# A change to a kernel

A Trainium2 kernel in Tile. Each change is traced through the code before it is run; then its result is given, and at the end why.

## The inputs

From the reference program:

~~~python
D_MODEL = 2048
BATCH = 1
SEQ = 256
DEPTH = 2
D_MIX = D_MODEL
HEAD_DIM = 128
D_ATTN = D_MIX // 2
D_GMLP = D_MIX - D_ATTN
N_HEADS = D_ATTN // HEAD_DIM
GMLP_GROUP = 128
N_GMLP_GROUPS = D_GMLP // GMLP_GROUP
CHUNK = 128
DILATED_PATTERNS = ((128, 1), (512, 4), (2048, 16))
BLK = 64
ROPE_THETA = 10000.0
D_FF = -(-(8 * D_MODEL) // (3 * 256)) * 256
D_IN = 3 * D_ATTN + 2 * D_GMLP
EPS = 1e-6
NEG = -1e30
kernel_name = "hybrid_dilated_attn_gmlp_encoder"
_drawn_inputs = setup_inputs
def setup_inputs(seed: int = 0) -> dict:
    key = jax.random.key(seed)
    ks = jax.random.split(key, 14)
    f32 = jnp.float32
    nrm = lambda k, shape, scale: jax.random.normal(k, shape, f32) * scale
    gain = lambda k, shape: 1.0 + 0.02 * jax.random.normal(k, shape, f32)
    return {
        "x": jax.random.normal(ks[0], (BATCH, SEQ, D_MODEL), f32),
        "norm1_g": gain(ks[1], (DEPTH, D_MODEL)),
        "w_in": nrm(ks[2], (DEPTH, D_MODEL, D_IN), D_MODEL ** -0.5),
        "gmlp_ln_g": gain(ks[3], (DEPTH, D_GMLP)),
        "w_spatial": nrm(ks[4], (DEPTH, N_GMLP_GROUPS, CHUNK, CHUNK), CHUNK ** -0.5),
        "b_spatial": gain(ks[5], (DEPTH, N_GMLP_GROUPS, CHUNK)),
        "mix_norm_attn_g": gain(ks[6], (DEPTH, D_ATTN)),
        "mix_norm_gmlp_g": gain(ks[7], (DEPTH, D_GMLP)),
        "w_out": nrm(ks[8], (DEPTH, D_MIX, D_MODEL), D_MIX ** -0.5),
        "norm2_g": gain(ks[9], (DEPTH, D_MODEL)),
        "w_gate": nrm(ks[10], (DEPTH, D_MODEL, D_FF), D_MODEL ** -0.5),
        "w_up": nrm(ks[11], (DEPTH, D_MODEL, D_FF), D_MODEL ** -0.5),
        "w_down": nrm(ks[12], (DEPTH, D_FF, D_MODEL), D_FF ** -0.5),
        "final_g": gain(ks[13], (D_MODEL,)),
    }
def setup_inputs(seed=0):
    import zlib
    import numpy as np
    out = dict(_drawn_inputs(seed))
    spreads = {}
    factors = {'gmlp_ln_g': 5.87,
     'b_spatial': 5.575,
     'mix_norm_attn_g': 3.695,
     'mix_norm_gmlp_g': 3.834,
     'norm2_g': 3.74,
     'final_g': 2.786}
    for name, (base, spread) in spreads.items():
        noise = np.random.default_rng([zlib.crc32(name.encode()), seed]).standard_normal(out[name].shape)
        drawn = base * np.exp(spread * noise) if base else spread * noise
        out[name] = __import__('jax').numpy.asarray(drawn.astype(out[name].dtype))
    for name, factor in factors.items():
        out[name] = (out[name] * factor).astype(out[name].dtype)
    return out
~~~

## The kernel

This version passes the check below.

~~~python
from contextlib import ExitStack
import concourse.bass as bass
import concourse.tile as tile
from concourse import mybir
from concourse._compat import with_exitstack
from concourse.masks import make_identity
F32 = mybir.dt.float32
F32R = mybir.dt.float32r
AF = mybir.ActivationFunctionType
ALU = mybir.AluOpType
AX = mybir.AxisListType
P = 128
D = 2048
SEQ = 256
DEPTH = 2
NT = SEQ // P
HD = 128
NH = 8
DA = NH * HD
DG = D - DA
NG = DG // P
DFF = 5632
DIN = 3 * DA + 2 * DG
NB = 512
KD = D // P
EPS = 1e-6
NEG = -1e30
SCALE = HD ** -0.5
KR = 4
GC = 2 * KD + 2 * 8
FF_PARTS = (6, 5)
CH = 1024
KCH = {"tok": 2, "feat": 4}
LA_DMA = 2
LA_SPLIT = 3
START = 2
WARM = 4
TAIL = 3
TERMS = ((0, 0), (0, 1), (1, 0))
W_IN = (("q", 0, 0), ("k", 2, 0), ("v", 4, 0), ("q", 1, 1), ("k", 3, 1), ("v", 5, 1),
        ("gv", 8, 0), ("gv", 9, 1), ("u", 6, 0), ("u", 7, 1))
def _units():
    for l in range(DEPTH):
        for what, blk, half in W_IN:
            yield l, "w_in", "tok", 0, KD, blk * NB, what, half
        for what, row, kt in (("oa", 0, NH), ("og", DA, NG)):
            for m in range(KD // 2):
                yield l, "w_out", "feat", row, kt, m * 2 * P, what, m
        j0 = 0
        for i, nj in enumerate(FF_PARTS):
            for m in range(2 * j0, 2 * (j0 + nj)):
                yield l, "w_gate", "feat", 0, KD, m * 2 * P, "gate", m
                yield l, "w_up", "feat", 0, KD, m * 2 * P, "up", m
            form, width = ("feat", 2 * P) if l + 1 < DEPTH else ("tok", NB)
            for m in range(D // width):
                yield l, "w_down", form, j0 * NB, nj * KR, m * width, f"down{i}", m
            j0 += nj
@with_exitstack
def encoder_kernel(ctx: ExitStack, tc: tile.TileContext, x, w, ws, lng, cols, fg, cs, msk, out):
    nc = tc.nc
    PSUM = bass.MemoryType.PSUM
    cpool = ctx.enter_context(tc.tile_pool(name="const", bufs=1))
    xpool = ctx.enter_context(tc.tile_pool(name="x", bufs=5))
    hpool = ctx.enter_context(tc.tile_pool(name="h", bufs=4))
    mpool = ctx.enter_context(tc.tile_pool(name="mf", bufs=6))
    rawp = ctx.enter_context(tc.tile_pool(name="raw", bufs=3))
    hip = ctx.enter_context(tc.tile_pool(name="hi", bufs=4))
    lop = ctx.enter_context(tc.tile_pool(name="lo", bufs=4))
    s4p = ctx.enter_context(tc.tile_pool(name="s4", bufs=4))
    s2p = ctx.enter_context(tc.tile_pool(name="s2", bufs=2))
    smp = ctx.enter_context(tc.tile_pool(name="small", bufs=4))
    mmp = ctx.enter_context(tc.tile_pool(name="mm", bufs=2, space=PSUM))
    sdp = ctx.enter_context(tc.tile_pool(name="sd", bufs=4, space=PSUM))
    ctx.enter_context(tc.manual_schedule())
    ident = cpool.tile([P, P], F32, name="ident")
    make_identity(nc, ident)
    ones = cpool.tile([P, P], F32, name="ones")
    nc.vector.memset(ones, 1.0)
    mhalf = cpool.tile([P, 1], F32, name="mhalf")
    nc.vector.memset(mhalf, -0.5)
    early = cpool.tile([P, 1], F32, name="early")
    nc.scalar.activation(out=early, in_=ones[:, :1], func=AF.Copy)
    warm = sdp.tile([P, P], F32, tag="sd", name="warm")
    for _ in range(WARM):
        nc.tensor.matmul(warm, lhsT=ident, rhs=ident, start=True, stop=True)
    xt = [xpool.tile([P, KR, SEQ], F32, tag="x", name=f"xt_{b}") for b in range(KD // KR)]
    colt = cpool.tile([P, DEPTH * (GC + NG)], F32, name="colt")
    cst = cpool.tile([P, NT, 2, HD], F32, name="cst")
    mskt = cpool.tile([P, NT, SEQ], F32, name="mskt")
    csr = cpool.tile([P, NT, 2, HD], F32, name="csr")
    def load_x(k0, k1):
        b = k0 // KR
        nc.sync.dma_start(out=xt[b][:, k0 - b * KR:k1 - b * KR, :], in_=x[:, k0:k1, :])
    def xpair(m):
        return xt[m // 2][:, 2 * (m % 2):2 * (m % 2) + 2, :]
    def gcol(l, which, k):
        return colt[:, l * GC + {"n1": 0, "a": KD, "g": KD + 8, "n2": KD + 16}[which] + k:][:, 0:1]
    def bcol(l, g):
        c = DEPTH * GC + l * NG + g
        return colt[:, c:c + 1]
    tasks = []
    state = {"slot": 0, "seq": 0}
    def spawn(gen, delay=0, cost=1):
        state["seq"] += 1
        tasks.append([state["slot"] + delay, state["seq"], gen, cost])
    def step(task):
        try:
            n = next(task[2])
            task[0] = state["slot"] + (n or 0)
        except StopIteration:
            tasks.remove(task)
    def run_side(limit=2):
        done = 0
        for task in sorted(tasks, key=lambda z: z[1]):
            if done >= limit:
                break
            if task[0] <= state["slot"]:
                step(task)
                done += task[3]
    def force(cond):
        while not cond():
            assert tasks, "nothing left to run"
            step(min(tasks, key=lambda z: (z[0], z[1])))
    class KTiles:
        def __init__(self, pool, tag, name):
            self.t = pool.tile([P, KR, 2, SEQ], F32R, tag=tag, name=name)
            self.ready = [False] * KR
        def part(self, hl, k, t):
            return self.t[:, k, hl, t * P:(t + 1) * P]
    def put_split(kt, k, src, g):
        hi = kt.t[:, k, 0, :]
        nc.scalar.activation(out=hi, in_=src, func=AF.Copy, scale=g)
        nc.vector.scalar_tensor_tensor(
            out=kt.t[:, k, 1, :], in0=src, scalar=g, in1=hi.bitcast(F32), op0=ALU.mult, op1=ALU.subtract
        )
        kt.ready[k] = True
    def put_split2(kt, k, src):
        hi = kt.t[:, k:k + 2, 0, :]
        nc.scalar.activation(out=hi, in_=src, func=AF.Copy)
        nc.vector.tensor_tensor(out=kt.t[:, k:k + 2, 1, :], in0=src, in1=hi.bitcast(F32), op=ALU.subtract)
        kt.ready[k] = kt.ready[k + 1] = True
    def split_evac(dst, src):
        hi, lo = (dst[:, i].rearrange("p a b -> p (a b)") for i in range(2))
        nc.scalar.activation(out=hi, in_=src, func=AF.Copy)
        nc.vector.tensor_tensor(out=lo, in0=src, in1=hi.bitcast(F32), op=ALU.subtract)
    def transposes(src, k, name):
        ps = sdp.tile([P, 2, NT, P], F32, tag="sd", name=name)
        for j in range(2):
            for t in range(NT):
                nc.tensor.transpose(ps[:, j, t, :], src[:, t, (k + j) * P:(k + j + 1) * P], ident)
        return ps
    def rstd_of(ss, n, name):
        r = smp.tile([P, NT], F32, tag="rstd", name=f"rstd_{name}", bufs=4)
        nc.vector.tensor_scalar(out=r, in0=ss, scalar1=1.0 / n, scalar2=EPS, op0=ALU.mult, op1=ALU.add)
        nc.gpsimd.tensor_tensor(out=r, in0=r, in1=mhalf.to_broadcast([P, NT]), op=ALU.pow)
        return r
    def rstd_over_features(sq, n, name):
        ps = sdp.tile([P, NT], F32, tag="sd", name=f"ss_{name}")
        for t in range(NT):
            nc.tensor.matmul(
                ps[:, t:t + 1], lhsT=sq[:, t * P:(t + 1) * P], rhs=ones[:, :1], start=True, stop=True
            )
        return rstd_of(ps, n, name)
    def to_row(r, name):
        diag = s2p.tile([P, NT, P], F32, tag="sm", name=f"diag_{name}")
        for t in range(NT):
            nc.vector.tensor_scalar(out=diag[:, t, :], in0=ident, scalar1=r[:, t:t + 1], scalar2=None, op0=ALU.mult)
        yield 1
        ps = sdp.tile([P, SEQ], F32, tag="sd", name=f"row_{name}")
        nc.tensor.matmul(ps, lhsT=ones, rhs=diag.rearrange("p t q -> p (t q)"), start=True, stop=True)
        row = smp.tile([P, SEQ], F32, tag="rb", name=f"rb_{name}", bufs=1)
        nc.scalar.activation(out=row, in_=ps, func=AF.Copy)
        return row
    class Norm:
        def __init__(self, l, which):
            self.l, self.which = l, which
            self.acc = s2p.tile([P, 2, SEQ], F32, tag="acc", name=f"acc_{which}_{l}", bufs=1)
            self.blocks = [None] * (KD // KR)
            self.n = 0
            self.rstd = None
        def put(self, m):
            l, w = self.l, self.which
            b, k = divmod(2 * m, KR)
            if self.blocks[b] is None:
                self.blocks[b] = KTiles(hpool, "h", f"h_{w}_{l}_{b}")
            for j in range(2):
                put_split(self.blocks[b], k + j, xt[b][:, k + j, :], gcol(l, w, 2 * m + j))
        def square(self, m):
            assert m == self.n
            if m == 0:
                nc.scalar.activation(out=self.acc, in_=xpair(m), func=AF.Square)
            else:
                sq = s2p.tile([P, 2, SEQ], F32, tag="junk", name=f"sq_{self.which}_{self.l}_{m}", bufs=1)
                nc.scalar.activation(out=sq, in_=xpair(m), func=AF.Square)
                nc.gpsimd.tensor_tensor(out=self.acc, in0=self.acc, in1=sq, op=ALU.add)
            self.n += 1
        def finish(self):
            name = f"{self.which}_{self.l}"
            a0 = self.acc[:, 0, :]
            nc.vector.tensor_tensor(out=a0, in0=a0, in1=self.acc[:, 1, :], op=ALU.add)
            yield 1
            r = rstd_over_features(a0, D, name)
            if self.which == "n2":
                yield 1
                r = yield from to_row(r, name)
            self.rstd = r
        def pair(self, m):
            self.square(m)
            yield 1
            self.put(m)
            if self.n == KD // 2:
                yield from self.finish()
        def early(self, m, wait):
            self.put(m)
            yield wait
            self.square(m)
            if self.n == KD // 2:
                yield 1
                yield from self.finish()
        def scale(self, t):
            force(lambda: self.rstd is not None)
            return self.rstd[:, t:t + 1]
        def row(self):
            force(lambda: self.rstd is not None)
            return self.rstd
        def lhs(self, k):
            force(lambda: self.blocks[k // KR] is not None and self.blocks[k // KR].ready[k % KR])
            return self.blocks[k // KR], k % KR
    class Mixer:
        def __init__(self, l, norm):
            self.l, self.norm = l, norm
            self.qk = {}
            self.done_heads = 0
            self.a = [None, None]
            self.g = [None, None]
            self.s2 = s2p.tile([P, SEQ], F32, tag="s2a", name=f"s2a_{l}", bufs=1)
            self.o = None
            self.ssg = smp.tile([P, NT, 2], F32, tag="ssg", name=f"ssg_{l}")
            self.v = [None, None]
            self.u = [None, None]
            self.gv = None
            self.csr = False
            self.gv_ready = False
        def load(self):
            l = self.l
            self.lng = s4p.tile([P, DG], F32, tag="s4", name=f"lng_{l}")
            self.ws = s4p.tile([P, NG, P], F32, tag="s4", name=f"ws_{l}")
            nc.sync.dma_start(out=self.ws, in_=ws[l])
            nc.sync.dma_start(out=self.lng, in_=lng[l:l + 1, :].to_broadcast([P, DG]))
            yield 0
        def rope(self, name, half, ps):
            if not self.csr:
                while self.norm.rstd is None:
                    yield 1
                for t in range(NT):
                    nc.vector.tensor_scalar(
                        out=csr[:, t], in0=cst[:, t], scalar1=self.norm.scale(t), scalar2=None, op0=ALU.mult
                    )
                self.csr = True
            dst = s4p.tile([P, NT, NB], F32, tag="s4", name=f"{name}n_{self.l}_{half}")
            for t in range(NT):
                src = ps[:, t].rearrange("p (h d) -> p h d", d=HD)
                a = dst[:, t, :].rearrange("p (h d) -> p h d", d=HD)
                b = s2p.tile([P, 4, HD], F32, tag="junk", name=f"rb_{name}_{self.l}_{half}_{t}", bufs=1)
                cos = csr[:, t:t + 1, 0, :].to_broadcast([P, 4, HD])
                h2 = HD // 2
                sn = csr[:, t:t + 1, 1, :]
                nc.vector.tensor_tensor(out=a, in0=src, in1=cos, op=ALU.mult)
                nc.vector.tensor_tensor(
                    out=b[:, :, :h2], in0=src[:, :, h2:], in1=sn[:, :, :h2].to_broadcast([P, 4, h2]), op=ALU.mult
                )
                nc.vector.tensor_tensor(
                    out=b[:, :, h2:], in0=src[:, :, :h2], in1=sn[:, :, h2:].to_broadcast([P, 4, h2]), op=ALU.mult
                )
                nc.vector.tensor_tensor(
                    out=dst[:, t, :], in0=dst[:, t, :], in1=b.rearrange("p h d -> p (h d)"), op=ALU.add
                )
                yield 1
            self.qk[name, half] = dst
            if name == "k":
                for h in range(4):
                    spawn(self.head(half * 4 + h), delay=2, cost=2)
        def value(self, half, ps):
            v = mpool.tile([P, 2, NT, NB], F32R, tag="mf", name=f"v_{self.l}_{half}")
            if half == 0:
                self.o = mpool.tile([P, NH, SEQ], F32, tag="mf", name=f"o_{self.l}")
            for t in range(NT):
                nc.scalar.activation(out=v[:, 0, t, :], in_=ps[:, t], func=AF.Copy, scale=self.norm.scale(t))
                nc.vector.scalar_tensor_tensor(
                    out=v[:, 1, t, :], in0=ps[:, t], scalar=self.norm.scale(t), in1=v[:, 0, t, :].bitcast(F32),
                    op0=ALU.mult, op1=ALU.subtract,
                )
            self.v[half] = v
        def head(self, h):
            l = self.l
            half, hh = divmod(h, 4)
            q, k = self.qk["q", half], self.qk["k", half]
            ps = sdp.tile([P, 2, NT, P], F32, tag="sd", name=f"qkp_{l}_{h}")
            for i, src in enumerate((q, k)):
                for t in range(NT):
                    nc.tensor.transpose(ps[:, i, t, :], src[:, t, hh * HD:(hh + 1) * HD], ident)
            qkT = s2p.tile([P, 2, 2, SEQ], F32R, tag="qkT", name=f"qkT_{l}_{h}")
            split_evac(qkT, ps.rearrange("p a t q -> p (a t q)"))
            yield 2
            sp = sdp.tile([P, NT, SEQ], F32, tag="sd", name=f"sp_{l}_{h}")
            for t in range(NT):
                for n, (a, b) in enumerate(TERMS):
                    nc.tensor.matmul(
                        sp[:, t, :], lhsT=qkT[:, a, 0, t * P:(t + 1) * P], rhs=qkT[:, b, 1, :],
                        start=(n == 0), stop=(n == len(TERMS) - 1),
                    )
            sm = s2p.tile([P, NT, SEQ], F32, tag="sm", name=f"sm_{l}_{h}")
            nc.vector.scalar_tensor_tensor(
                out=sm.rearrange("p t k -> p (t k)"), in0=sp.rearrange("p t k -> p (t k)"), scalar=SCALE,
                in1=mskt.rearrange("p t k -> p (t k)"), op0=ALU.mult, op1=ALU.add,
            )
            mx = smp.tile([P, NT], F32, tag="mx", name=f"mx_{l}_{h}")
            nc.vector.tensor_reduce(out=mx, in_=sm, axis=AX.X, op=ALU.max, negate=True)
            den = smp.tile([P, NT], F32, tag="den", name=f"den_{l}_{h}")
            for t in range(NT):
                nc.scalar.activation(
                    out=sm[:, t, :], in_=sm[:, t, :], func=AF.Exp, bias=mx[:, t:t + 1], accum_out=den[:, t:t + 1]
                )
            rden = smp.tile([P, NT], F32, tag="rden", name=f"rden_{l}_{h}")
            nc.vector.reciprocal(out=rden, in_=den)
            for t in range(NT):
                nc.vector.tensor_scalar(
                    out=sm[:, t, :], in0=sm[:, t, :], scalar1=rden[:, t:t + 1], scalar2=None, op0=ALU.mult
                )
            yield 3
            pt = sdp.tile([P, NT, NT, P], F32, tag="sd", name=f"ptp_{l}_{h}")
            for c in range(NT):
                for t in range(NT):
                    nc.tensor.transpose(pt[:, c, t, :], sm[:, t, c * P:(c + 1) * P], ident)
            pT = s2p.tile([P, 2, NT, SEQ], F32R, tag="pT", name=f"pT_{l}_{h}")
            split_evac(pT, pt.rearrange("p c t q -> p (c t q)"))
            yield 2
            while self.v[half] is None:
                yield 1
            v = self.v[half]
            op = sdp.tile([P, SEQ], F32, tag="sd", name=f"op_{l}_{h}")
            for c in range(NT):
                for n, (a, b) in enumerate(TERMS):
                    nc.tensor.matmul(
                        op, lhsT=v[:, a, c, hh * HD:(hh + 1) * HD], rhs=pT[:, b, c, :],
                        start=(c == 0 and n == 0), stop=(c == NT - 1 and n == len(TERMS) - 1),
                    )
            nc.scalar.activation(out=self.o[:, h, :], in_=op, func=AF.Copy, scale=gcol(l, "a", h))
            if self.done_heads == 0:
                nc.scalar.activation(out=self.s2, in_=op, func=AF.Square)
            else:
                sq = s2p.tile([P, SEQ], F32, tag="junk", name=f"sqa_{l}_{h}", bufs=1)
                nc.scalar.activation(out=sq, in_=op, func=AF.Square)
                nc.vector.tensor_tensor(out=self.s2, in0=self.s2, in1=sq, op=ALU.add)
            self.done_heads += 1
            if self.done_heads == NH:
                yield 2
                r = rstd_over_features(self.s2, DA, f"a_{l}")
                yield 1
                r = yield from to_row(r, f"a_{l}")
                for b in range(2):
                    self.a[b] = KTiles(mpool, "mf", f"a_{l}_{b}")
                    for k in range(0, KR, 2):
                        yield 1
                        src = self.o[:, b * KR + k:b * KR + k + 2, :]
                        nc.vector.tensor_tensor(
                            out=src, in0=src, in1=r.rearrange("p (a t) -> p a t", a=1).to_broadcast([P, 2, SEQ]), op=ALU.mult
                        )
                        put_split2(self.a[b], k, src)
        def gate_v(self, half, ps):
            if self.gv is None:
                self.gv = mpool.tile([P, NT, DG], F32, tag="mf", name=f"gv_{self.l}")
                self.bn = smp.tile([P, NT, 2, 6], F32, tag="bn", name=f"bn_{self.l}", bufs=1)
            for t in range(NT):
                dst = self.gv[:, t, half * NB:(half + 1) * NB]
                nc.scalar.activation(out=dst, in_=ps[:, t], func=AF.Gelu, scale=self.norm.scale(t))
                nc.vector.bn_stats(out=self.bn[:, t, half, :], in_=dst)
            if half == 1:
                spawn(self.layernorm())
        def layernorm(self):
            l = self.l
            mv = smp.tile([P, NT, 2], F32, tag="mv", name=f"mv_{l}", bufs=1)
            for t in range(NT):
                nc.vector.bn_aggr(out=mv[:, t, :], in_=self.bn[:, t])
            ve = smp.tile([P, NT], F32, tag="ve", name=f"ve_{l}", bufs=1)
            nc.vector.tensor_scalar(out=ve, in0=mv[:, :, 1], scalar1=EPS, scalar2=None, op0=ALU.add)
            r = smp.tile([P, NT], F32, tag="lnr", name=f"lnr_{l}", bufs=1)
            nc.gpsimd.tensor_tensor(out=r, in0=ve, in1=mhalf.to_broadcast([P, NT]), op=ALU.pow)
            yield 1
            for t in range(NT):
                nc.vector.tensor_scalar(
                    out=self.gv[:, t, :], in0=self.gv[:, t, :], scalar1=mv[:, t, 0:1], scalar2=r[:, t:t + 1],
                    op0=ALU.subtract, op1=ALU.mult,
                )
                nc.vector.tensor_tensor(out=self.gv[:, t, :], in0=self.gv[:, t, :], in1=self.lng, op=ALU.mult)
                yield 1
            yield 1
            self.gv_ready = True
        def gate_u(self, half, ps):
            u = s4p.tile([P, NT, NB], F32, tag="s4", name=f"u_{self.l}_{half}")
            for t in range(NT):
                nc.scalar.activation(out=u[:, t, :], in_=ps[:, t], func=AF.Gelu, scale=self.norm.scale(t))
            spawn(self.gating(half, u))
        def gating(self, half, u):
            l = self.l
            while not self.gv_ready:
                yield 1
            for g0 in (0, 2):
                mp = sdp.tile([P, 2, NT, P], F32, tag="sd", name=f"mix_{l}_{half}_{g0}")
                for j in range(2):
                    g = half * 4 + g0 + j
                    nc.tensor.matmul(
                        mp[:, j], lhsT=self.ws[:, g, :], rhs=self.gv[:, :, g * P:(g + 1) * P], start=True, stop=True
                    )
                for j in range(2):
                    g = half * 4 + g0 + j
                    uu = u[:, :, (g0 + j) * P:(g0 + j + 1) * P]
                    nc.vector.scalar_tensor_tensor(
                        out=uu, in0=mp[:, j], scalar=bcol(l, g), in1=uu, op0=ALU.add, op1=ALU.mult
                    )
                yield 1
            for t in range(NT):
                junk = s2p.tile([P, NB], F32, tag="junk", name=f"junkg_{l}_{half}_{t}", bufs=1)
                nc.scalar.activation(out=junk, in_=u[:, t, :], func=AF.Square, accum_out=self.ssg[:, t, half:half + 1])
            self.u[half] = u
            if half == 0:
                return
            tot = smp.tile([P, NT], F32, tag="totg", name=f"totg_{l}")
            nc.vector.tensor_tensor(out=tot, in0=self.ssg[:, :, 0], in1=self.ssg[:, :, 1], op=ALU.add)
            r = rstd_of(tot, DG, f"g_{l}")
            yield 1
            for b, u in enumerate(self.u):
                for t in range(NT):
                    nc.scalar.activation(out=u[:, t, :], in_=u[:, t, :], func=AF.Copy, scale=r[:, t:t + 1])
                yield 2
                kt = KTiles(mpool, "mf", f"g_{l}_{b}")
                self.g[b] = kt
                for k in (0, 2):
                    ps = transposes(u, k, f"tpg_{l}_{b}_{k}")
                    yield 1
                    for j in range(2):
                        put_split(kt, k + j, ps[:, j].rearrange("p t q -> p (t q)"), gcol(l, "g", b * KR + k + j))
        def lhs_a(self, k):
            force(lambda: self.a[k // KR] is not None and self.a[k // KR].ready[k % KR])
            return self.a[k // KR], k % KR
        def lhs_g(self, k):
            force(lambda: self.g[k // KR] is not None and self.g[k // KR].ready[k % KR])
            return self.g[k // KR], k % KR
    def add_halves(m, ps):
        xb = xpair(m)
        for i in range(2):
            nc.vector.tensor_tensor(out=xb, in0=ps[:, :, i * SEQ:(i + 1) * SEQ], in1=xb, op=ALU.add)
    class Ffn:
        def __init__(self, l, norm):
            self.l, self.norm = l, norm
            self.blocks = {}
            self.nat = None
        def scaled(self, what, m, ps):
            t = s4p.tile([P, 2, 2, SEQ], F32, tag="s4", name=f"{what}_{self.l}_{m}")
            rb = self.norm.row().rearrange("p (a t) -> p a t", a=1).to_broadcast([P, 4, SEQ])
            nc.vector.tensor_tensor(
                out=t.rearrange("p f a t -> p (f a) t"), in0=ps.rearrange("p f (a t) -> p (f a) t", a=2), in1=rb,
                op=ALU.mult,
            )
            return t
        def gate(self, m, ps):
            t = self.scaled("gt", m, ps)
            sil = s2p.tile([P, 2, SEQ], F32, tag="sm", name=f"sil_{self.l}_{m}")
            nc.vector.tensor_tensor(out=sil, in0=t[:, :, 0, :], in1=t[:, :, 1, :], op=ALU.add)
            nc.scalar.activation(out=sil, in_=sil, func=AF.Silu)
            self.sil = sil
        def up(self, m, ps):
            t = self.scaled("up", m, ps)
            ff = t[:, :, 0, :]
            nc.vector.tensor_tensor(out=ff, in0=ff, in1=t[:, :, 1, :], op=ALU.add)
            nc.vector.tensor_tensor(out=ff, in0=ff, in1=self.sil, op=ALU.mult)
            j, k = divmod(2 * m, KR)
            if j not in self.blocks:
                self.blocks[j] = KTiles(mpool, "mf", f"ff_{self.l}_{j}")
            put_split2(self.blocks[j], k, ff)
        def lhs(self, k):
            j = k // KR
            force(lambda: j in self.blocks and self.blocks[j].ready[k % KR])
            return self.blocks[j], k % KR
        def turn(self):
            self.nat = []
            for b in range(D // NB):
                nat = xpool.tile([P, NT, NB], F32, tag="x", name=f"xn_{b}")
                for t in range(NT):
                    ps = sdp.tile([P, KR, P], F32, tag="sd", name=f"tpx_{b}_{t}")
                    for k in range(KR):
                        nc.tensor.transpose(ps[:, k, :], xt[b][:, k, t * P:(t + 1) * P], ident)
                    yield 1
                    nc.scalar.activation(out=nat[:, t, :], in_=ps.rearrange("p k d -> p (k d)"), func=AF.Copy)
                self.nat.append(nat)
                yield 1
        def down(self, n, ps, ts=range(NT)):
            force(lambda: self.nat is not None and len(self.nat) > n)
            for t in ts:
                xb = self.nat[n][:, t, :]
                nc.vector.tensor_tensor(out=xb, in0=ps[:, t], in1=xb, op=ALU.add)
    class Final:
        def __init__(self, nat):
            self.nat = nat
            self.ss = smp.tile([P, NT, D // NB], F32, tag="ssx", name="ss_f", bufs=1)
            self.fg = hpool.tile([P, D], F32, tag="h", name="fg")
            nc.sync.dma_start(out=self.fg, in_=fg.to_broadcast([P, D]))
            self.pre = smp.tile([P, NT], F32, tag="pre", name="pre_f", bufs=1)
        def square(self, b, t):
            junk = s2p.tile([P, NB], F32, tag="junk", name=f"junk_f_{b}_{t}", bufs=1)
            nc.scalar.activation(
                out=junk, in_=self.nat[b][:, t, :], func=AF.Square, accum_out=self.ss[:, t, b:b + 1]
            )
        def block(self, b):
            for t in range(NT):
                self.square(b, t)
            for t in range(NT):
                xb = self.nat[b][:, t, :]
                nc.vector.tensor_tensor(out=xb, in0=xb, in1=self.fg[:, b * NB:(b + 1) * NB], op=ALU.mult)
            if b == D // NB - 2:
                tot = smp.tile([P, NT], F32, tag="tot", name="tot_f", bufs=1)
                nc.vector.tensor_reduce(out=tot, in_=self.ss[:, :, :b + 1], axis=AX.X, op=ALU.add)
                nc.vector.tensor_scalar(
                    out=self.pre, in0=tot, scalar1=1.0 / D, scalar2=EPS, op0=ALU.mult, op1=ALU.add
                )
            yield 0
        def last(self, t):
            n = D // NB - 1
            self.square(n, t)
            ms = smp.tile([P, 1], F32, tag="msf", name=f"ms_f_{t}", bufs=2)
            nc.vector.tensor_scalar(
                out=ms, in0=self.ss[:, t, n:n + 1], scalar1=1.0 / D, scalar2=self.pre[:, t:t + 1],
                op0=ALU.mult, op1=ALU.add,
            )
            r = smp.tile([P, 1], F32, tag="rf", name=f"r_f_{t}", bufs=2)
            nc.gpsimd.tensor_tensor(out=r, in0=ms, in1=mhalf, op=ALU.pow)
            for b in range(n + 1):
                sl = slice(b * NB, (b + 1) * NB)
                xb = self.nat[b][:, t, :]
                if b == n:
                    nc.vector.scalar_tensor_tensor(
                        out=xb, in0=xb, scalar=r, in1=self.fg[:, sl], op0=ALU.mult, op1=ALU.mult
                    )
                elif b == 1:
                    nc.scalar.activation(out=xb, in_=xb, func=AF.Copy, scale=r)
                else:
                    nc.vector.tensor_scalar(out=xb, in0=xb, scalar1=r, scalar2=None, op0=ALU.mult)
                nc.sync.dma_start(out=out[t * P:(t + 1) * P, sl], in_=xb)
    norms, mixers, ffns = {}, {}, {}
    final = None
    last_part = f"down{len(FF_PARTS) - 1}"
    def before(l, what, idx):
        nonlocal final
        if (what, idx) == ("q", 0):
            mixers[l] = Mixer(l, norms["n1", l])
        elif (what, idx) == ("gv", 0):
            spawn(mixers[l].load())
        elif (what, idx) == ("og", 0):
            norms["n2", l] = Norm(l, "n2")
        elif (what, idx) == ("gate", 0):
            ffns[l] = Ffn(l, norms["n2", l])
            if l + 1 == DEPTH:
                spawn(ffns[l].turn(), delay=8)
        elif (what, idx) == (last_part, 0):
            if l + 1 < DEPTH:
                norms["n1", l + 1] = Norm(l + 1, "n1")
            else:
                final = Final(ffns[l].nat)
    def lhs(l, what, idx, k):
        if what == "oa":
            return mixers[l].lhs_a(k)
        if what == "og":
            return mixers[l].lhs_g(k)
        if what in ("gate", "up"):
            return norms["n2", l].lhs(k)
        if what.startswith("down"):
            return ffns[l].lhs(sum(FF_PARTS[:int(what[4:])]) * KR + k)
        return norms["n1", l].lhs(k)
    def done(l, what, idx, ps, ts=range(NT)):
        if what in ("q", "k"):
            spawn(mixers[l].rope(what, idx, ps))
        elif what == "v":
            mixers[l].value(idx, ps)
        elif what == "gv":
            mixers[l].gate_v(idx, ps)
        elif what == "u":
            mixers[l].gate_u(idx, ps)
        elif what in ("oa", "og"):
            add_halves(idx, ps)
            if what == "og":
                spawn(norms["n2", l].pair(idx), delay=1)
        elif what == "gate":
            ffns[l].gate(idx, ps)
        elif what == "up":
            ffns[l].up(idx, ps)
        elif l + 1 < DEPTH:
            add_halves(idx, ps)
            if what == last_part:
                spawn(norms["n1", l + 1].pair(idx), delay=1)
        else:
            ffns[l].down(idx, ps, ts)
            if what == last_part:
                if idx < D // NB - 1:
                    spawn(final.block(idx), delay=2)
                else:
                    for t in ts:
                        final.last(t)
    units = list(_units())
    chunks = [(u, k) for u, un in enumerate(units) for k in range(0, un[4], KCH[un[2]])]
    raw_t, hl_t = {}, {}
    pos = {"dma": 0, "split": 0}
    def dma_to(i):
        while pos["dma"] <= min(i, len(chunks) // 2 - 1):
            r = pos["dma"]
            t = rawp.tile([P, 2, CH], F32, tag="raw", name=f"raw_{r}")
            if r < START:
                for c in range(2):
                    nc.sync.dma_start(out=t[:, c], in_=w[r, :, c])
                    if r == 0 and c == 0:
                        load_x(2, KR)
            else:
                nc.sync.dma_start(out=t, in_=w[r])
            raw_t[r] = t
            pos["dma"] += 1
    def split_to(i):
        while pos["split"] <= min(i, len(chunks) - 1):
            c = pos["split"]
            src = raw_t[c // 2][:, c % 2]
            hi = hip.tile([P, CH], F32R, tag="hi", name=f"hi_{c}")
            lo = lop.tile([P, CH], F32R, tag="lo", name=f"lo_{c}")
            pieces = 2 if c == 0 else 1
            for p in range(pieces):
                sl = slice(p * CH // pieces, (p + 1) * CH // pieces)
                nc.scalar.activation(out=hi[:, sl], in_=src[:, sl], func=AF.Copy)
                nc.vector.tensor_tensor(out=lo[:, sl], in0=src[:, sl], in1=hi[:, sl].bitcast(F32), op=ALU.subtract)
            kc = KCH[units[chunks[c][0]][2]]
            hl_t[c] = tuple(z.rearrange("p (k n) -> p k n", k=kc) for z in (hi, lo))
            if c % 2:
                del raw_t[c // 2]
            pos["split"] += 1
    norms["n1", 0] = Norm(0, "n1")
    load_x(0, 2)
    nc.sync.dma_start(out=colt, in_=cols)
    for b in range(KD // KR):
        dma_to(b)
        if b + 1 < KD // KR:
            load_x((b + 1) * KR, (b + 2) * KR)
    nc.sync.dma_start(out=cst, in_=cs)
    nc.sync.dma_start(out=mskt, in_=msk)
    first = [norms["n1", 0].early(m, 5) for m in range(KD // 2)]
    next(first[0])
    split_to(0)
    next(first[1])
    for m, gen in enumerate(first):
        spawn(gen, delay=m + 3 if m < 2 else m - 2)
    ps, ready = None, []
    for i, (u, k0) in enumerate(chunks):
        state["slot"] = i
        l, _, form, _, kt, _, what, idx = units[u]
        dma_to(i // 2 + LA_DMA)
        split_to(i + min(LA_SPLIT, 1 + i // 2))
        if k0 == 0:
            before(l, what, idx)
            ps = mmp.tile([P, 2, NB], F32, tag="mm", name=f"mm_{u}")
        acts = [lhs(l, what, idx, k0 + j) for j in range(KCH[form])]
        ready.append((k0, acts, hl_t.pop(i)))
        if i + 1 < len(chunks) and i >= len(chunks) - TAIL:
            continue
        for t in range(2):
            for k1, acts, wt in ready:
                for j, (a, ka) in enumerate(acts):
                    k = k1 + j
                    if form == "tok":
                        for n, (hl, wl) in enumerate(TERMS):
                            nc.tensor.matmul(
                                ps[:, t], lhsT=a.part(hl, ka, t), rhs=wt[wl][:, j, :],
                                start=(k == 0 and n == 0), stop=(k == kt - 1 and n == len(TERMS) - 1),
                            )
                        continue
                    lo_first = k == kt - 1
                    for wl in (1, 0) if lo_first else (0, 1):
                        nc.tensor.matmul(
                            ps[:, t, :SEQ if wl else 2 * SEQ], lhsT=wt[wl][:, j, t * P:(t + 1) * P],
                            rhs=a.t[:, ka, 0, :] if wl else a.t[:, ka].rearrange("p a t -> p (a t)"),
                            start=(k == 0 and wl == 0), stop=(lo_first and wl == 0),
                        )
            if i + 1 == len(chunks):
                done(l, what, idx, ps, (t,))
        ready.clear()
        if k0 + KCH[form] == kt and i + 1 < len(chunks):
            done(l, what, idx, ps)
        run_side()
    force(lambda: not tasks)
_NAMES = ["x", "w", "ws", "lng", "cols", "fg", "cs", "msk"]
def _stream(np, weights):
    parts = []
    for l, name, form, row, kt, col, _, _ in _units():
        kc = KCH[form]
        n = CH // kc
        a = weights[name][l, row:row + kt * P, col:col + n].reshape(kt // kc, kc, P, n)
        parts.append(a.transpose(0, 2, 1, 3).reshape(kt // kc, P, CH))
    a = np.concatenate(parts)
    return a.reshape(len(a) // 2, 2, P, CH).transpose(0, 2, 1, 3)
def _constants(np):
    pos = np.arange(SEQ, dtype=np.float32)
    inv = np.float32(10000.0) ** (-np.arange(0, HD, 2, dtype=np.float32) / np.float32(HD))
    ang = (pos[:, None] * inv[None, :].astype(np.float32)).astype(np.float32)
    cos, sin = np.cos(ang), np.sin(ang)
    cs = np.stack([np.concatenate([cos, cos], 1), np.concatenate([-sin, sin], 1)], 1).astype(np.float32)
    cs = cs.reshape(NT, P, 2, HD).transpose(1, 0, 2, 3)
    i = np.arange(SEQ)
    d = i[None, :] - i[:, None]
    count = np.zeros((SEQ, SEQ), np.int64)
    for window, dil in ((128, 1), (512, 4), (2048, 16)):
        side = window // (2 * dil)
        count += (d % dil == 0) & (np.abs(d) // dil <= side)
    m = np.where(count > 0, np.log(np.maximum(count, 1)), NEG).astype(np.float32)
    m = m.reshape(NT, P, SEQ).transpose(1, 0, 2)
    return np.ascontiguousarray(cs), np.ascontiguousarray(m)
def kernel(x, norm1_g, w_in, gmlp_ln_g, w_spatial, b_spatial, mix_norm_attn_g, mix_norm_gmlp_g, w_out,
           norm2_g, w_gate, w_up, w_down, final_g):
    import numpy as np
    import concourse.bacc as bacc
    from concourse.bass_utils import run_bass_kernel_spmd
    f = lambda a: np.asarray(a)
    x, w_spatial, final_g = f(x), f(w_spatial), f(final_g)
    per = [np.concatenate([f(g)[l].reshape(-1, P).T for g in (norm1_g, mix_norm_attn_g, mix_norm_gmlp_g, norm2_g)], 1)
           for l in range(DEPTH)]
    per += [f(b_spatial)[l].T for l in range(DEPTH)]
    cs, msk = _constants(np)
    data = {
        "x": x.reshape(SEQ, KD, P).transpose(2, 1, 0),
        "w": _stream(np, {"w_in": f(w_in), "w_out": f(w_out), "w_gate": f(w_gate), "w_up": f(w_up), "w_down": f(w_down)}),
        "ws": w_spatial.transpose(0, 3, 1, 2),
        "lng": f(gmlp_ln_g),
        "cols": np.concatenate(per, 1),
        "fg": final_g.reshape(1, D),
        "cs": cs,
        "msk": msk,
    }
    nc = bacc.Bacc("TRN2", target_bir_lowering=False, num_devices=1)
    arrays, args = {}, []
    for name in _NAMES:
        a = np.ascontiguousarray(data[name])
        arrays[f"in_{name}"] = a
        args.append(nc.dram_tensor(f"in_{name}", a.shape, mybir.dt.from_np(a.dtype), kind="ExternalInput").ap())
    args.append(nc.dram_tensor("out_0", (SEQ, D), F32, kind="ExternalOutput").ap())
    with tile.TileContext(nc) as tc:
        encoder_kernel(tc, *args)
    r = run_bass_kernel_spmd(nc, [arrays], core_ids=[0])
    return r.results[0]["out_0"].reshape(1, SEQ, D)
~~~

## The check

Each version is built for the chip and then run in the instruction-level simulator with its race detector on. The run must end, and the outputs must be finite and agree with the reference within bounds. A version can fail by a data race, a semaphore race, a deadlock, NaN or inf, wrong values, a read of memory that it has not written, or a refusal by the build. The simulator fills memory that was never written with NaN and refuses most reads of bytes that still belong to an earlier tile. Tile gives a tile its slot at its first write; tiles of one tag take their slots in the order in which the code first writes them, while other ready work may be reordered; a deadlock over slots is found when the kernel is built. The race detector takes semaphore waits and drains, with what follows from them, as order. Queue order serves between TensorE's matmuls and transposes, except in the row-tile case below; on another engine it does not order a compute instruction's write after an earlier compute instruction's read, whatever the distance. It also counts as data races, when nothing orders them, two engines on one PSUM bank and 32-partition quadrant, reads included; two matmuls from different row tiles of one tiling mode into one bank and quadrant; and two Pool instructions in which different Q7 cores both read or both write the same 16 partitions, the cores being counted from each operand's start partition. A wait on an engine's compute instruction covers its earlier compute instructions. Most reads of SBUF or PSUM bytes last written under another tensor's name are refused, padding included.

## Change 1, to the kernel above

~~~diff
--- before.py
+++ after.py
@@ -28,21 +28,25 @@
 SCALE = HD ** -0.5
 KR = 4
 GC = 2 * KD + 2 * 8
-FF_PARTS = (6, 5)
+FF_PARTS = (4, 4, 3)
 CH = 1024
 KCH = {"tok": 2, "feat": 4}
-LA_DMA = 2
+LA_DMA = 3
 LA_SPLIT = 3
 START = 2
 WARM = 4
 TAIL = 3
 TERMS = ((0, 0), (0, 1), (1, 0))
-W_IN = (("q", 0, 0), ("k", 2, 0), ("v", 4, 0), ("q", 1, 1), ("k", 3, 1), ("v", 5, 1),
-        ("gv", 8, 0), ("gv", 9, 1), ("u", 6, 0), ("u", 7, 1))
+W_IN = tuple(
+    [("v", "tok", 2 * DA + i * NB, i) for i in range(2)]
+    + [(what, "feat", c + m * 2 * P, m) for m in range(NH // 2) for what, c in (("q", 0), ("k", DA))]
+    + [("gv", "tok", 3 * DA + DG + i * NB, i) for i in range(2)]
+    + [("u", "tok", 3 * DA + i * NB, i) for i in range(2)]
+)
 def _units():
     for l in range(DEPTH):
-        for what, blk, half in W_IN:
-            yield l, "w_in", "tok", 0, KD, blk * NB, what, half
+        for what, form, col, idx in W_IN:
+            yield l, "w_in", form, 0, KD, col, what, idx
         for what, row, kt in (("oa", 0, NH), ("og", DA, NG)):
             for m in range(KD // 2):
                 yield l, "w_out", "feat", row, kt, m * 2 * P, what, m
@@ -62,8 +66,8 @@
     cpool = ctx.enter_context(tc.tile_pool(name="const", bufs=1))
     xpool = ctx.enter_context(tc.tile_pool(name="x", bufs=5))
     hpool = ctx.enter_context(tc.tile_pool(name="h", bufs=4))
-    mpool = ctx.enter_context(tc.tile_pool(name="mf", bufs=6))
-    rawp = ctx.enter_context(tc.tile_pool(name="raw", bufs=3))
+    mpool = ctx.enter_context(tc.tile_pool(name="mf", bufs=5))
+    rawp = ctx.enter_context(tc.tile_pool(name="raw", bufs=4))
     hip = ctx.enter_context(tc.tile_pool(name="hi", bufs=4))
     lop = ctx.enter_context(tc.tile_pool(name="lo", bufs=4))
     s4p = ctx.enter_context(tc.tile_pool(name="s4", bufs=4))
@@ -85,9 +89,9 @@
         nc.tensor.matmul(warm, lhsT=ident, rhs=ident, start=True, stop=True)
     xt = [xpool.tile([P, KR, SEQ], F32, tag="x", name=f"xt_{b}") for b in range(KD // KR)]
     colt = cpool.tile([P, DEPTH * (GC + NG)], F32, name="colt")
-    cst = cpool.tile([P, NT, 2, HD], F32, name="cst")
+    cst = cpool.tile([P, 2, SEQ], F32, name="cst")
     mskt = cpool.tile([P, NT, SEQ], F32, name="mskt")
-    csr = cpool.tile([P, NT, 2, HD], F32, name="csr")
+    csr = cpool.tile([P, 2, SEQ], F32, name="csr")
     def load_x(k0, k1):
         b = k0 // KR
         nc.sync.dma_start(out=xt[b][:, k0 - b * KR:k1 - b * KR, :], in_=x[:, k0:k1, :])
@@ -177,7 +181,7 @@
             self.acc = s2p.tile([P, 2, SEQ], F32, tag="acc", name=f"acc_{which}_{l}", bufs=1)
             self.blocks = [None] * (KD // KR)
             self.n = 0
-            self.rstd = None
+            self.rstd = self.rb = None
         def put(self, m):
             l, w = self.l, self.which
             b, k = divmod(2 * m, KR)
@@ -199,11 +203,9 @@
             a0 = self.acc[:, 0, :]
             nc.vector.tensor_tensor(out=a0, in0=a0, in1=self.acc[:, 1, :], op=ALU.add)
             yield 1
-            r = rstd_over_features(a0, D, name)
-            if self.which == "n2":
-                yield 1
-                r = yield from to_row(r, name)
-            self.rstd = r
+            self.rstd = rstd_over_features(a0, D, name)
+            yield 1
+            self.rb = yield from to_row(self.rstd, name)
         def pair(self, m):
             self.square(m)
             yield 1
@@ -221,8 +223,8 @@
             force(lambda: self.rstd is not None)
             return self.rstd[:, t:t + 1]
         def row(self):
-            force(lambda: self.rstd is not None)
-            return self.rstd
+            force(lambda: self.rb is not None)
+            return self.rb
         def lhs(self, k):
             force(lambda: self.blocks[k // KR] is not None and self.blocks[k // KR].ready[k % KR])
             return self.blocks[k // KR], k % KR
@@ -248,39 +250,37 @@
             nc.sync.dma_start(out=self.ws, in_=ws[l])
             nc.sync.dma_start(out=self.lng, in_=lng[l:l + 1, :].to_broadcast([P, DG]))
             yield 0
-        def rope(self, name, half, ps):
+        def rope(self, name, m, ps):
+            s = s2p.tile([P, 2, SEQ], F32, tag="rp", name=f"s_{name}_{self.l}_{m}", bufs=3)
+            nc.scalar.activation(out=s, in_=ps[:, :, SEQ:], func=AF.Copy)
+            nc.vector.tensor_tensor(out=s, in0=ps[:, :, :SEQ], in1=s, op=ALU.add)
+            spawn(self.turn(name, m, s))
+        def turn(self, name, m, s):
+            while self.norm.rb is None:
+                yield 1
             if not self.csr:
-                while self.norm.rstd is None:
-                    yield 1
-                for t in range(NT):
-                    nc.vector.tensor_scalar(
-                        out=csr[:, t], in0=cst[:, t], scalar1=self.norm.scale(t), scalar2=None, op0=ALU.mult
-                    )
+                nc.vector.tensor_tensor(
+                    out=csr, in0=cst, in1=self.norm.rb.rearrange("p (a t) -> p a t", a=1).to_broadcast([P, 2, SEQ]), op=ALU.mult
+                )
                 self.csr = True
-            dst = s4p.tile([P, NT, NB], F32, tag="s4", name=f"{name}n_{self.l}_{half}")
-            for t in range(NT):
-                src = ps[:, t].rearrange("p (h d) -> p h d", d=HD)
-                a = dst[:, t, :].rearrange("p (h d) -> p h d", d=HD)
-                b = s2p.tile([P, 4, HD], F32, tag="junk", name=f"rb_{name}_{self.l}_{half}_{t}", bufs=1)
-                cos = csr[:, t:t + 1, 0, :].to_broadcast([P, 4, HD])
-                h2 = HD // 2
-                sn = csr[:, t:t + 1, 1, :]
-                nc.vector.tensor_tensor(out=a, in0=src, in1=cos, op=ALU.mult)
-                nc.vector.tensor_tensor(
-                    out=b[:, :, :h2], in0=src[:, :, h2:], in1=sn[:, :, :h2].to_broadcast([P, 4, h2]), op=ALU.mult
-                )
-                nc.vector.tensor_tensor(
-                    out=b[:, :, h2:], in0=src[:, :, :h2], in1=sn[:, :, h2:].to_broadcast([P, 4, h2]), op=ALU.mult
-                )
-                nc.vector.tensor_tensor(
-                    out=dst[:, t, :], in0=dst[:, t, :], in1=b.rearrange("p h d -> p (h d)"), op=ALU.add
-                )
-                yield 1
-            self.qk[name, half] = dst
+            a = s2p.tile([P, 2, SEQ], F32, tag="rp", name=f"ra_{name}_{self.l}_{m}", bufs=3)
+            b = s2p.tile([P, 2, SEQ], F32, tag="rp", name=f"rb_{name}_{self.l}_{m}", bufs=3)
+            cos, sin = csr[:, 0:1, :], csr[:, 1:2, :]
+            nc.gpsimd.tensor_tensor(out=a, in0=s, in1=cos.to_broadcast([P, 2, SEQ]), op=ALU.mult)
+            h = HD // 2
+            for to, of in ((slice(0, h), slice(h, HD)), (slice(h, HD), slice(0, h))):
+                nc.vector.tensor_tensor(out=b[to], in0=s[of], in1=sin[of].to_broadcast([h, 2, SEQ]), op=ALU.mult)
+            yield 1
+            nc.vector.tensor_tensor(out=a, in0=a, in1=b, op=ALU.add)
+            dst = s4p.tile([P, 2, 2, SEQ], F32R, tag="s4", name=f"{name}T_{self.l}_{m}")
+            split_evac(dst, a.rearrange("p f t -> p (f t)"))
+            self.qk[name, m] = dst
             if name == "k":
-                for h in range(4):
-                    spawn(self.head(half * 4 + h), delay=2, cost=2)
+                for f in range(2):
+                    spawn(self.head(2 * m + f), delay=2, cost=2)
         def value(self, half, ps):
+            while self.norm.rstd is None:
+                yield 1
             v = mpool.tile([P, 2, NT, NB], F32R, tag="mf", name=f"v_{self.l}_{half}")
             if half == 0:
                 self.o = mpool.tile([P, NH, SEQ], F32, tag="mf", name=f"o_{self.l}")
@@ -290,23 +290,18 @@
                     out=v[:, 1, t, :], in0=ps[:, t], scalar=self.norm.scale(t), in1=v[:, 0, t, :].bitcast(F32),
                     op0=ALU.mult, op1=ALU.subtract,
                 )
+                yield 1
             self.v[half] = v
         def head(self, h):
             l = self.l
+            m, f = divmod(h, 2)
             half, hh = divmod(h, 4)
-            q, k = self.qk["q", half], self.qk["k", half]
-            ps = sdp.tile([P, 2, NT, P], F32, tag="sd", name=f"qkp_{l}_{h}")
-            for i, src in enumerate((q, k)):
-                for t in range(NT):
-                    nc.tensor.transpose(ps[:, i, t, :], src[:, t, hh * HD:(hh + 1) * HD], ident)
-            qkT = s2p.tile([P, 2, 2, SEQ], F32R, tag="qkT", name=f"qkT_{l}_{h}")
-            split_evac(qkT, ps.rearrange("p a t q -> p (a t q)"))
-            yield 2
+            q, k = self.qk["q", m], self.qk["k", m]
             sp = sdp.tile([P, NT, SEQ], F32, tag="sd", name=f"sp_{l}_{h}")
             for t in range(NT):
                 for n, (a, b) in enumerate(TERMS):
                     nc.tensor.matmul(
-                        sp[:, t, :], lhsT=qkT[:, a, 0, t * P:(t + 1) * P], rhs=qkT[:, b, 1, :],
+                        sp[:, t, :], lhsT=q[:, a, f, t * P:(t + 1) * P], rhs=k[:, b, f, :],
                         start=(n == 0), stop=(n == len(TERMS) - 1),
                     )
             sm = s2p.tile([P, NT, SEQ], F32, tag="sm", name=f"sm_{l}_{h}")
@@ -551,9 +546,9 @@
     last_part = f"down{len(FF_PARTS) - 1}"
     def before(l, what, idx):
         nonlocal final
-        if (what, idx) == ("q", 0):
+        if (what, idx) == ("v", 0):
             mixers[l] = Mixer(l, norms["n1", l])
-        elif (what, idx) == ("gv", 0):
+        elif (what, idx) == ("gv", 1):
             spawn(mixers[l].load())
         elif (what, idx) == ("og", 0):
             norms["n2", l] = Norm(l, "n2")
@@ -578,9 +573,9 @@
         return norms["n1", l].lhs(k)
     def done(l, what, idx, ps, ts=range(NT)):
         if what in ("q", "k"):
-            spawn(mixers[l].rope(what, idx, ps))
+            mixers[l].rope(what, idx, ps)
         elif what == "v":
-            mixers[l].value(idx, ps)
+            spawn(mixers[l].value(idx, ps))
         elif what == "gv":
             mixers[l].gate_v(idx, ps)
         elif what == "u":
@@ -662,6 +657,7 @@
         if k0 == 0:
             before(l, what, idx)
             ps = mmp.tile([P, 2, NB], F32, tag="mm", name=f"mm_{u}")
+            bank = [ps, mmp.tile([P, 2, NB], F32, tag="mm", name="mm_end") if u + 1 == len(units) else ps]
         acts = [lhs(l, what, idx, k0 + j) for j in range(KCH[form])]
         ready.append((k0, acts, hl_t.pop(i)))
         if i + 1 < len(chunks) and i >= len(chunks) - TAIL:
@@ -673,7 +669,7 @@
                     if form == "tok":
                         for n, (hl, wl) in enumerate(TERMS):
                             nc.tensor.matmul(
-                                ps[:, t], lhsT=a.part(hl, ka, t), rhs=wt[wl][:, j, :],
+                                bank[t][:, t], lhsT=a.part(hl, ka, t), rhs=wt[wl][:, j, :],
                                 start=(k == 0 and n == 0), stop=(k == kt - 1 and n == len(TERMS) - 1),
                             )
                         continue
@@ -685,7 +681,7 @@
                             start=(k == 0 and wl == 0), stop=(lo_first and wl == 0),
                         )
             if i + 1 == len(chunks):
-                done(l, what, idx, ps, (t,))
+                done(l, what, idx, bank[t], (t,))
         ready.clear()
         if k0 + KCH[form] == kt and i + 1 < len(chunks):
             done(l, what, idx, ps)
@@ -706,8 +702,7 @@
     inv = np.float32(10000.0) ** (-np.arange(0, HD, 2, dtype=np.float32) / np.float32(HD))
     ang = (pos[:, None] * inv[None, :].astype(np.float32)).astype(np.float32)
     cos, sin = np.cos(ang), np.sin(ang)
-    cs = np.stack([np.concatenate([cos, cos], 1), np.concatenate([-sin, sin], 1)], 1).astype(np.float32)
-    cs = cs.reshape(NT, P, 2, HD).transpose(1, 0, 2, 3)
+    cs = np.stack([np.concatenate([cos, cos], 1).T, np.concatenate([sin, -sin], 1).T], 1).astype(np.float32)
     i = np.arange(SEQ)
     d = i[None, :] - i[:, None]
     count = np.zeros((SEQ, SEQ), np.int64)
~~~

### Trace

1. The diff, in order.
 - Constants: FF_PARTS goes to (4,4,3), LA_DMA to 3. W_IN now puts v first, then q/k as four "feat" pairs each, then gv and u.
 - Pools: mf 6→5, raw 3→4.
 - `cst`, `csr`: reshaped to [P,2,SEQ].
 - Norm: `rb` is added, and `finish` always runs `to_row`.
 - `rope`/`turn`: new tag "rp" with bufs=3 for `s`, `a`, `b`. The rotation is feature-major, and q/k splits go into "s4".
 - `value`: becomes a generator that holds its mm tile until rstd exists.
 - `head`: drops transposes and qkT.
 - `before`/`done`: rewired; rope is called at once and value is spawned.
 - End: a second mm tile `mm_end` serves the last unit.
 - `_constants`: cs is transposed, with the sine sign swapped.

2. Space. mf loses 8 KiB, raw gains 8, the two qkT slots (4 KiB each) go, and rp adds 3 × 2 KiB. `cst` and `csr` stay at 2 KiB each. The total falls by 2 KiB. PSUM stays at mm 2×2 banks plus sd 4 banks, which is 8. Space is not an issue.

3. Rotation values and legality. `b[0:64] = s[64:128]*sin[64:128]`, and the second half of the table is now `-sin`, so b[0:64] = -sin·s[hi]. The other half gets +sin·s[lo]. That equals the former table. Both SBUF inputs start at the same partition (64 and 64, or 0 and 0), so the different-quadrant hazard in the Trainium skill's VectorE page does not arise. The GpSimd multiply touches only SBUF: `s`, `csr`, `a`. In `rope`, the Vector add has one PSUM input. All legal.

4. Does `value` holding mm tiles block PE? v0 takes chunks 0-7, v1 8-15, q0 16-19. Hand run of the norm tasks under `run_side(limit=2)`: squares 0 to 7 fall at slots 3,4,5,6,7,8,9,10. `finish` adds at 11, makes rstd at 12, diag at 13 and the row at 14. value(0) polls from 7, then emits t=0 at 12 and t=1 at 13, and ends at 14. mm_2 (q0) is first written at 16, after every read of mm_0 is emitted. value(1) emits at 15 and 16 and ends at 17; mm_3 starts at 20. The rstd matmuls precede both on PE. This closes.

5. The "rp" tag. Lines: `s = s2p.tile(... tag="rp" ... bufs=3)` is written inside `rope`, which `done` calls immediately. `a` and `b` are written in `turn`, a spawned task: `spawn(self.turn(name, m, s))`. One rotation needs all three slots, since `b` is written from `s` while `a` waits for `a + b`. Question: can another `s` be written before the previous turn has written its `a` and `b`? That depends on `run_side`: tasks go by age, and `head` has `cost=2`, which uses the whole limit of 2.

6. First trips. q0 done at 19: turn q0 step 1 (csr, a, b) at 19, step 2 at 20. k0 done at 23: step 1 at 23, step 2 at 24, which spawns head0 and head1 with delay 2, ready at 26.
 - 26: head0 step 1, ready 29.
 - 27: q1 done, s_q1 written; head1 step 1 uses the limit, ready 30.
 - 28: turn q1 step 1 writes a_q1, b_q1.
 - 29: head0 step 2, ready 31. 30: head1 step 2, ready 32.
 - 31: k1 done. s_k1 takes the slot of s_q1, whose readers were emitted at 28. head0 step 3 runs.
 - 32: head1 step 3.
 - 33: turn q1 step 2, then turn k1 step 1. a_k1 and b_k1 follow the last reads of a_q1 and b_q1. 
 Nothing is stuck so far.

7. Middle trips.
 - 34: turn k1 step 2; head2 and head3 are spawned, ready 36.
 - 35: q2 done, s_q2 written, turn q2 step 1 (a_q2, b_q2), ready 36.
 - 36: head2 (older than turn q2) step 1, ready 39. 37: head3 step 1, ready 40.
 - 38: turn q2 step 2; a_q2 and b_q2 are finished.
 - 39: k2 done, s_k2 written, turn k2 spawned. head2 is older and ready: step 2, ready 41. The limit is spent.
 - 40: head3 step 2, ready 42. 41: head2 step 3. 42: head3 step 3. v[0] exists, so neither polls. Turn k2 has not run.
 - 43: q3 done. `done` comes before `run_side`, so s_q3 is written now. Then turn k2 step 1 runs and writes a_k2 and b_k2.

8. Does some `force` run turn k2 between 39 and 43? In chunks 40-43 `lhs` asks only for `norms["n1", 0].lhs`, and those blocks were ready by slot 5; the condition is true at once and no task is stepped. The assumption about order stands.

9. Slots at 43. First-write order in the tag is s_k2, s_q3, a_k2, b_k2. Three slots hold s_k2, s_q3, a_k2.
 - s_k2 is freed only after the two Vector writes of b_k2 read it.
 - a_k2 is freed only after `a = a + b` and the evacuation, which need b_k2.
 - s_q3 is freed only after turn q3 writes a_q3 and b_q3, whose first writes come after b_k2 in the same tag.
 So b_k2 waits for a slot that only b_k2 or its successors can release. Reordering other ready work does not help, because tiles of one tag are first written in code order. This is a closed cycle.

10. Remaining places. `mm_end` at the last unit gives t=0 and t=1 separate banks, `bank[t][:, t]` is what `down` reads, and unit N-1's tile is evacuated earlier. The raw tiles with LA_DMA 3 and 4 slots trail the splits as before. The "rb" slot of n1 is last read by the `csr` multiply, well before `a_l`'s row. None of these comes ahead of the cycle.

11. Weighing. The cycle in tag "rp" is fixed by the Python order of emission in layer 0 and holds on every schedule. Tile meets it while assigning slots, before any run. No operand refusal and no race was found ahead of it. The forecast is a deadlock over slots, found at build.

Verdict before the run: it deadlocks (chance of passing: 4 in 100).

### Result

The version deadlocked.

~~~text
DeadlockException: Deadlock detected!
Tile raw_27_1457 (needed by I-1458, InstDMACopy from kernel.py::617) is waiting for a slot of tag 'raw' of pool 'raw' (bufs=4); all of that tag's slots are held by raw_23_1197, raw_24_1259, raw_25_1325, raw_26_1376.
Tile rb_k_0_2_1316 (needed by I-1318, InstTensorTensor from kernel.py::272) is waiting for a slot of tag 'rp' of pool 's2' (bufs=3); all of that tag's slots are held by ra_k_0_2_1315, s_k_0_2_1186, s_q_0_3_1312.
If the tiles on a line above must be live at the same time, raise bufs= for their tag or give some of them another tag.
  line 743, in kernel: with tile.TileContext(nc) as tc:
~~~

## Trying a fix

Step 9 found this fault. `rb_k_0_2` (I-1318) lacks an `rp` slot because `s_k_0_2`, `s_q_0_3` and `ra_k_0_2` hold all three; `raw_27` is likely stalled behind it. A repair must finish each turn before the next `s`, so `rope` runs it directly; another slot would leave the count dependent on `run_side`.

~~~diff
--- before.py
+++ after.py
@@ -255,11 +255,9 @@
             nc.scalar.activation(out=s, in_=ps[:, :, SEQ:], func=AF.Copy)
             nc.vector.tensor_tensor(out=s, in0=ps[:, :, :SEQ], in1=s, op=ALU.add)
-            spawn(self.turn(name, m, s))
+            self.turn(name, m, s)
         def turn(self, name, m, s):
-            while self.norm.rb is None:
-                yield 1
             if not self.csr:
                 nc.vector.tensor_tensor(
-                    out=csr, in0=cst, in1=self.norm.rb.rearrange("p (a t) -> p a t", a=1).to_broadcast([P, 2, SEQ]), op=ALU.mult
+                    out=csr, in0=cst, in1=self.norm.row().rearrange("p (a t) -> p a t", a=1).to_broadcast([P, 2, SEQ]), op=ALU.mult
                 )
                 self.csr = True
@@ -271,5 +269,4 @@
             for to, of in ((slice(0, h), slice(h, HD)), (slice(h, HD), slice(0, h))):
                 nc.vector.tensor_tensor(out=b[to], in0=s[of], in1=sin[of].to_broadcast([h, 2, SEQ]), op=ALU.mult)
-            yield 1
             nc.vector.tensor_tensor(out=a, in0=a, in1=b, op=ALU.add)
             dst = s4p.tile([P, 2, 2, SEQ], F32R, tag="s4", name=f"{name}T_{self.l}_{m}")
~~~

Each rotation now emits `s`, `a`, `b` and their last reads before the next `s`, so three `rp` slots always suffice and no space is added. `row()` forces the norm if needed; by slot 19 it is ready. The heads start by slot 25 and each pair finishes within eight slots, so `s4`, with four slots, trails safely. The five `mf` slots also hold by count. What remains is a fault in later code that the deadlock hid. Chance of passing: 85 in 100.

The patched version passed the check.

The run confirms that no slot is short any more; it shows nothing of how the tasks interleave, and the patched version was not run on a chip. For the check the patch cures the fault: `s`, `a`, `b` and their last reads are emitted in one call. It gives up the deferred `turn`, with the `yield 1` between its halves. "A repair must finish each turn before the next `s`" is too strong: in step 6, s_k1 is written at 31 and turn q1 finishes at 33, with nothing stuck.

## Why change 1 failed

The rule that decides the case is the check's own: tiles of one tag are first written in the order in which the code writes them, so a tile cannot pass an earlier one to get a slot.

Before the change, no rotation tile was written at unit end: `rope` as a whole was a spawned task. Its `b`, in tag "junk" with one slot, was written and last read before the next `yield 1`, and its `dst` had its slot in "s4". So no rotation held two tiles of one tag at once.

On a chip. The build stops while the instructions are being ordered, so no program exists and nothing reaches a chip.

The trace in hindsight. The forecast was right. Steps 7 to 9 decided it, and they hold: the slot-by-slot run to 43 gives the three holders and the waiter that the message names. The result also bears out step 8, that no `force` ran turn k2 early. A recount gives the same 2 KiB fall in space and the row at slot 14. The trace did not predict the waiting `raw` tile, and no second fault showed when the patched version ran.

To carry over. When one tile of a tag is written at once and its partners in a deferred task, run the task queue slot by slot, with costs and limit, and check that the tag has slots enough if the next unit's tile is written between them.
